# A change to a kernel

A Trainium2 kernel in raw Bass. Each change is traced through the code before it is run; then its result is given, and at the end why.

## The inputs

From the reference program:

~~~python
D_MODEL = 1024
BATCH = 1
SEQ = 512
DEPTH = 1
CHUNK = 64
NORM_EPS = 1e-6
GDN_HEADS = 4
GDN_DK = 64
GDN_DV = 64
GDN_CONV = 4
DIFF_HEADS = 4
DIFF_DV = 64
DIFF_DQK = DIFF_DV // 2
Q_BLOCK = 128
SGU_GROUPS = 4
SGU_DG = 64
SGU_LEN = 128
SWA_HEADS = 4
SWA_KV_HEADS = 2
SWA_DH = 64
WINDOW = 128
WIN_CHUNKS = WINDOW // CHUNK
N_EXPERTS = 16
N_EXPERT_GROUPS = 4
EXPERTS_PER_GROUP = N_EXPERTS // N_EXPERT_GROUPS
TOP_K = 2
D_EXPERT = 512
GDN_W = GDN_HEADS * GDN_DV
DIFF_W = DIFF_HEADS * DIFF_DV
SGU_W = SGU_GROUPS * SGU_DG
SWA_W = SWA_HEADS * SWA_DH
SWA_KV_W = SWA_KV_HEADS * SWA_DH
D_MIX = GDN_W + DIFF_W + SGU_W + SWA_W
GDN_QKV = 2 * GDN_HEADS * GDN_DK + GDN_W
DIFF_QK = DIFF_HEADS * 2 * DIFF_DQK
SPLIT_SIZES = (GDN_QKV, GDN_W, GDN_HEADS, GDN_HEADS, DIFF_QK, DIFF_QK, DIFF_W, 2 * SGU_W, SWA_W, SWA_KV_W, SWA_KV_W)
D_IN = sum(SPLIT_SIZES)
kernel_name = "hybrid_parallel_heads_moe_encoder"
~~~

The reference program's inputs, by name, type and shape:

~~~text
x: float32 [1, 512, 1024]
c: float32 [1, 1024]
norm1: float32 [1, 1024]
norm2: float32 [1, 1024]
w_ada: float32 [1, 1024, 6144]
b_ada: float32 [1, 6144]
w_in: float32 [1, 1024, 2824]
b_in: float32 [1, 2824]
w_out: float32 [1, 1024, 1024]
b_out: float32 [1, 1024]
conv_w: float32 [1, 4, 768]
a_log: float32 [1, 4]
dt_bias: float32 [1, 4]
gdn_norm: float32 [1, 64]
lam_q1: float32 [1, 32]
lam_k1: float32 [1, 32]
lam_q2: float32 [1, 32]
lam_k2: float32 [1, 32]
diff_norm: float32 [1, 64]
sgu_norm: float32 [1, 4, 64]
sgu_w: float32 [1, 4, 128, 128]
sgu_b: float32 [1, 4, 128]
sinks: float32 [1, 4]
router_w: float32 [1024, 16]
router_b: float32 [16]
w_gate: float32 [1, 16, 1024, 512]
w_up: float32 [1, 16, 1024, 512]
w_down: float32 [1, 16, 512, 1024]
final_norm: float32 [1024]
~~~

## The kernel

This version passes the check below. Parts that the changes do not touch are left out, as marked.

~~~python
import math
import numpy as np
import concourse.bass as bass
from concourse import mybir
F32 = mybir.dt.float32
I32 = mybir.dt.int32
ALU = mybir.AluOpType
ACT = mybir.ActivationFunctionType
AX = mybir.AxisListType
P = 128
D = 1024
SEQ = 512
T = SEQ // P
K = D // P
CHUNK = 64
H = 4
DH = 64
E = 16
F = 512
D_IN = 2824
EPS = 1e-6
LAM_INIT = 0.8 - 0.6 * math.exp(0.0)
NEG = 1e30
KB = 1024
BASE = 16512
C_QKV, C_GATE, C_BQ, C_BK, C_BV, C_UV, C_DQ, C_DK, C_DV = 0, 768, 1032, 1288, 1544, 1800, 2312, 2568, 2696
INPUTS = ["x", "c", "norm1", "norm2", "w_ada", "b_ada", "w_in", "b_in", "w_out", "b_out", "conv_w", "a_log",
# ... lines 28 to 73 left out
def attention_units():
    return [("diff", t, h) for t in range(T) for h in range(H)] + [("swa", t, h) for t in range(T) for h in range(H)]
def slopes():
    s = [2.0 ** (-8.0 * (i + 1) / 8) for i in range(8)]
    return s[0::2], s[1::2]
def build(nc, a, out):
# ... lines 80 to 88 left out
    def sem(name):
        if name not in sems:
            sems[name] = nc.alloc_semaphore(name)
        return sems[name]
    product_ready = sem("product_ready")
    banks_read = {"act": sem("banks_read_by_scalar"), "dve": sem("banks_read_by_vector")}
    def at(name, shape, dt, kb):
        t = nc.alloc_sbuf_tensor_at(name, [P] + shape, dt, offset=BASE + int(kb * KB))
        assert BASE + kb * KB + math.prod(shape) * 4 <= 229344, name
        return t.ap()
    x = at("x", [T, D], F32, 0)
    mod2 = at("mod2", [4, D], F32, 16)
# ... lines 101 to 111 left out
    W = 114
# ... lines 113 to 128 left out
    AT = at("AT", [T, H, P], F32, 142)
# ... lines 130 to 134 left out
    R = at("R", [T, H, P], F32, 190)
    kT = at("kT", [T, H, P], F32, 32)
    qT = at("qT", [T, H, P], F32, 40)
    WT = at("WT", [T, H, P], F32, 150)
# ... lines 139 to 141 left out
    U = at("U", [T, H, DH], F32, 174)
# ... lines 143 to 146 left out
    S = at("S", [H, DH], F32, 52)
# ... lines 148 to 155 left out
    bobc = at("bobc", [D], F32, 110)
    n2bc = at("n2bc", [D], F32, 130)
    junk1k = at("junk1k", [D], F32, 110)
    junk_last = at("junk_last", [D], F32, 40)
    before = at("before", [P], F32, 76)
    sixteen = [at(f"sixteen{i}", [T, E], F32, 72 + 0.25 * i) for i in range(16)]
    sq = at("sq", [2 * H * DH], F32, 194)
# ... lines 163 to 165 left out
    oT = at("oT", [K, SEQ], F32, 64)
    ytmp = [at(f"ytmp{i}", [512], F32, 104 + 2 * i) for i in range(2)]
    h2_ring = [at(f"h2_ring{i}", [D], F32, 96 + 4 * i) for i in range(2)]
    h2T = at("h2T", [K, SEQ], F32, 80)
    off = [198.0]
    def small(name, shape, dt=F32):
        n = math.prod(shape) * 4 / KB
        off[0] = math.ceil(off[0] * 32) / 32
        off[0] += n
        return at(name, shape, dt, off[0] - n)
# ... lines 176 to 183 left out
    ss = small("ss", [T])
    rs = small("rs", [T])
# ... lines 186 to 214 left out
    wtok = small("wtok", [2, T])
    eps = small("eps", [1])
# ... lines 217 to 225 left out
    xgT = [at(f"xgT{b}", [K, P], F32, 40 + 4 * b) for b in range(2)]
    gated = [at(f"gated{b}", [F], F32, 48 + 2 * b) for b in range(2)]
    he = [at(f"he{b}", [F], F32, 52 + 2 * b) for b in range(2)]
    heT = [at(f"heT{b}", [4, P], F32, 56 + 2 * b) for b in range(2)]
    yo = [at(f"yo{b}", [D], F32, 64 + 4 * b) for b in range(2)]
    yb = [at(f"yb{b}", [2, D], F32, 80 + 8 * b) for b in range(2)]
    ym = at("ym", [D], F32, 72)
    fbc = at("fbc", [D], F32, 76)
    fout = [at(f"fout{b}", [D], F32, 32 + 4 * b) for b in range(2)]
    h2_dram = nc.dram_tensor("h2_rows", [SEQ, D], F32).ap()
    y_dram = nc.dram_tensor("expert_rows", [2 * SEQ, D], F32).ap()
    in_slot = at("in_slot", [2, T, P], F32, 64)
# ... lines 238 to 242 left out
    def wait_product(eng, *name):
        eng.wait_ge(product_ready, number[name] + 1)
    def wait_read(eng, *name):
        eng.wait_ge(banks_read[order[number[name]][1]], reader_count[number[name]])
    def chain(eng, step):
        count = {}
        def link(ins, signal=step):
            count[signal] = count.get(signal, 0) + 1
            ins.then_inc(signal, 1)
            eng.wait_ge(signal, count[signal])
        return link
    def nth(eng, scale, r, p, j, plus):
        v = r * (E * scale) + p * (2 * scale) + (j * scale + plus)
        return v if isinstance(v, int) else eng.snap(v)
    def nth_of_half(eng, scale, r, p, j, plus):
        v = r * (E // 2 * scale) + p * scale + (j // 2 * scale + plus)
        return v if isinstance(v, int) else eng.snap(v)
    def in_steps(eng, r, first, step, last):
        first(r)
        with eng.Fori(0, E // 2 - 1) as p:
            for j in (1, 2):
                step(r, p, j)
        last(r)
    def over_heads(v, n):
        return v.unsqueeze(2).to_broadcast([P, H, n])
    def per_head(m):
        return m.unsqueeze(1).to_broadcast([P, H, m.shape[-1]])
    psum = nc.alloc_psum_tensor("psum", [P, 8, 512], F32).ap()
    def bank(*name):
        return psum[:, number[name] % 8]
    def row(v):
        return v.partition_broadcast(P)
    w_ada = a["w_ada"][0].rearrange("(p j) n -> p j n", j=8)
# ... lines 276 to 284 left out
    logits_, scores, sel, mask, one1, one2, m16, u16, v16, sel2 = sixteen[:10]
# ... lines 286 to 292 left out
    with nc.Block() as block:
        @block.sync
        def _(sp):
# ... lines 296 to 305 left out
            for g in range(2):
                for kv in range(2):
                    c0 = C_DQ + (2 * kv + g) * DH
                    sp.dma_start(bcol[DH * kv:DH * kv + DH, 10 + g:11 + g], b_in[c0:c0 + DH].unsqueeze(1), allow_slow_non_contiguous=True).then_inc(sem("ld_bcol"), 16)
            sp.dma_start(bcol[:, 12:13], b_in[C_DK:C_DK + P].unsqueeze(1), allow_slow_non_contiguous=True).then_inc(sem("ld_bcol"), 16)
            sp.dma_start(w_qkv, w_in[:, :, 0:768]).then_inc(sem("ld_w0"), 16)
            for i in range(4):
                sp.dma_start(convc[:, :, i], a["conv_w"][0, i].rearrange("(c p) -> p c", p=P), allow_slow_non_contiguous=True).then_inc(sem("ld_conv"), 16)
            for nm, dst in (("a_log", alog), ("dt_bias", dtb), ("sinks", sink), ("gdn_norm", gnorm), ("diff_norm", dnorm)):
                sp.dma_start(dst, row(a[nm][0])).then_inc(sem("ld_small"), 16)
            for i, nm in enumerate(("lam_q1", "lam_k1", "lam_q2", "lam_k2")):
                sp.dma_start(lam4[:, i], row(a[nm][0])).then_inc(sem("ld_small"), 16)
            sp.dma_start(sgb, a["sgu_b"][0].rearrange("g p -> p g"), allow_slow_non_contiguous=True).then_inc(sem("ld_small"), 16)
            sp.dma_start(snorm, row(a["sgu_norm"][0].rearrange("g c -> (g c)"))).then_inc(sem("ld_small"), 16)
            sp.dma_start(rb, row(a["router_b"])).then_inc(sem("ld_small"), 16)
            sp.dma_start(rw, a["router_w"].rearrange("(k p) e -> p k e", p=P)).then_inc(sem("ld_small"), 16)
            sp.wait_ge(sem("acc_ready"), 4)
# ... lines 323 to 330 left out
            for i, (_, c0, n, o) in enumerate(zt_parts):
                sp.dma_start(btm[:, o:o + n], row(b_in[c0:c0 + n])).then_inc(sem("ld_btm"), 16)
            for b in range(4, 20):
                if b == 8:
# ... lines 335 to 346 left out
            sp.wait_ge(sem("biases"), 1)
            sp.dma_start(bobc, row(a["b_out"][0])).then_inc(sem("ld_bo"), 16)
            wait_read(sp, "mix", H - 1)
            sp.dma_start(w_o[1], w_out[:, :, 512:1024]).then_inc(sem("ld_wo"), 16)
            sp.dma_start(n2bc, row(a["norm2"][0])).then_inc(sem("ld_n2"), 16)
            def load_expert(b, e, i):
                for n, (nm, used, at_) in enumerate((("w_gate", "gate_made", i + 1), ("w_up", "up_made", i + 1), ("w_down", "y_made", i * 2 + 2))):
                    src = a[nm][0, bass.ds(e, 1)].rearrange("o (k p) n -> p (o k) n", p=P)
                    sp.wait_ge(sem(used), sp.snap(at_))
                    sp.dma_start(w_exp[b][n], src).then_inc(sem(f"ld_{nm}{b}"), 16)
            def expert_pass(r):
                with sp.Fori(0, E // 2) as p:
                    for b in range(2):
                        load_expert(b, p * 2 + b, r * 16 + p * 2 + b)
            for t in range(T):
                sp.wait_ge(sem("h2_ready"), t + 1)
                sp.dma_start(h2_dram[P * t:P * t + P], h2_ring[t % 2]).then_inc(sem(f"st_h2{t % 2}"), 16)
            sp.wait_ge(sem("st_h20"), 32)
            sp.wait_ge(sem("st_h21"), 32)
            expert_pass(0)
            sp.wait_ge(sem("rounds_ready"), 1)
            n_rounds = sp.value_load(rounds[0:1, 0:1], min_val=1, max_val=4)
            with sp.If(n_rounds > 1):
                with sp.Fori(1, n_rounds) as r:
                    expert_pass(r)
            sp.dma_start(fbc, row(a["final_norm"])).then_inc(sem("ld_fn"), 16)
            sp.wait_ge(sem("all_scattered"), 1)
            for t in range(T):
                if t >= 2:
                    sp.wait_ge(sem("yb_used"), t - 1)
                sp.dma_start(yb[t % 2], y_dram.rearrange("(t p k) d -> t p k d", p=P, k=2)[t]).then_inc(sem(f"ld_yb{t % 2}"), 16)
                if t >= 1:
                    sp.wait_ge(sem("out_ready"), t)
                    sp.dma_start(out[0, P * (t - 1):P * t], fout[(t - 1) % 2]).then_inc(sem(f"st_out{(t - 1) % 2}"), 16)
            sp.wait_ge(sem("out_ready"), T)
            sp.dma_start(out[0, P * (T - 1):P * T], fout[(T - 1) % 2]).then_inc(sem(f"st_out{(T - 1) % 2}"), 16)
            for i in range(2):
                sp.wait_ge(sem(f"st_out{i}"), 16 * T // 2)
        @block.gpsimd
        def _(gp):
            link = chain(gp, sem("pool_step"))
            g = nc.gpsimd
            def keep(m, pattern, base, cm, fill=0.0, op=ALU.is_ge):
                link(g.affine_select(out=m, in_=m, pattern=pattern, compare_op=op, fill=fill, base=base, channel_multiplier=cm))
# ... lines 391 to 413 left out
            def scale_heads(o, t, rs_, gain, signal):
                o4 = o.rearrange("p (h d) -> p h d", d=DH)
                link(g.tensor_tensor(o4, o4, over_heads(rs_[:, t], DH), ALU.mult))
                g.tensor_tensor(o4, o4, gain, ALU.mult).then_inc(signal, 1)
# ... lines 418 to 470 left out
            link(g.iota(pair, [[1, 2], [2 * P, T]], base=-4 * SEQ * 2, channel_multiplier=2, allow_small_or_imprecise_dtypes=True))
            g.iota(gw, [[0, T], [-1, 4]], base=4, channel_multiplier=0, allow_small_or_imprecise_dtypes=True).then_inc(sem("router_consts"), 1)
            link(g.memset(before, 1.0))
            g.affine_select(out=before, in_=before, pattern=[[1, P]], compare_op=ALU.is_ge, fill=0.0, base=-1,
# ... lines 475 to 479 left out
            gp.wait_ge(sem("st_h21"), 32)
            last_token, last_pair = gp.to_reg(SEQ - 1), gp.to_reg(2 * SEQ - 1)
            def gather(b):
                g.indirect_dma_start(xg[b], None, h2_dram, bass.IndirectOffsetOnAxis(idx_g[b], 0),
                                     bounds_check=last_token, oob_is_err=False).then_inc(sem(f"ld_xg{b}"), 16)
            def gather_next(r, p, j):
                b = j % 2
                gp.wait_ge(sem(f"idx_ready{b}"), nth_of_half(gp, 1, r, p, j, 2))
                gp.sem_inc(sem("gather_turn"), 1)
                gather(b)
            def scatter(r, p, j):
                b = j % 2
                done = nth_of_half(gp, 16, r, p, j, 16)
                gp.wait_ge(sem("y_read_act"), nth(gp, 1, r, p, j, 2))
                gp.wait_ge(sem("y_read_dve"), nth(gp, 1, r, p, j, 2))
                gp.sem_inc(sem("scatter_turn"), 1)
                g.indirect_dma_start(y_dram, bass.IndirectOffsetOnAxis(idx_s[b], 0), yo[b], None,
                                     bounds_check=last_pair, oob_is_err=False).then_inc(sem(f"scattered{b}"), 16)
                gp.wait_ge(sem(f"scattered{b}"), done)
                gp.sem_inc(sem(f"slot_free{b}"), 1)
# ... lines 500 to 503 left out
            def first(r):
                gather_next(r, 0, 0)
                gather_next(r, 0, 1)
            def step(r, p, j):
                gather_next(r, p, j + 1)
                scatter(r, p, j - 1)
            def last(r):
                scatter(r, 0, E - 2)
                scatter(r, 0, E - 1)
# ... lines 513 to 524 left out
        def _(pe):
            made = [0]
            mm, tr = nc.tensor.matmul, nc.tensor.transpose
            def begin(*name):
                n = number[name]
                assert n == made[0], (name, order[made[0]])
                made[0] += 1
                if n >= 8:
                    pe.wait_ge(banks_read[order[n - 8][1]], reader_count[n - 8])
                return psum[:, n % 8]
            def done(ins):
                ins.then_inc(product_ready, 1)
            def four(ps, t, lhs, rhs):
                for h in range(H):
                    last = mm(ps[:, P * h:P * h + P], lhs[:, t, h], rhs[:, t, h], start=True, stop=True)
                return last
            def modulation(b):
                ps = begin("mod", b)
                pe.wait_ge(sem("acc_ready"), b + 1)
                n = 512 if b < 4 else 256
                done(mm(ps[:, 0:n], ones, acc_ring[b % 2][:, 0:n], start=True, stop=True))
# ... lines 546 to 702 left out
            def key_blocks(n):
                kind, t, _ = units[n]
                return list(range(t + 1)) if kind == "diff" else list(range(0 if t else 1, 2))
            def transposed(n):
                ps = begin("pT", n)
                if units[n][0] == "diff":
                    pe.wait_ge(sem("p_ready"), n + 1)
                    p_ = pc[n % 2]
                else:
                    pe.wait_ge(sem("exp_ready"), 2 * n + 1)
                    p_ = p_sb[n % 2][0]
                for i, b in enumerate(key_blocks(n)):
                    last = tr(ps[:, P * i:P * i + P], p_[:, P * b:P * b + P], ident)
                done(last)
            def times_values(n):
                kind, t, h = units[n]
                blocks = key_blocks(n)
                ps = begin("pv", n)
                wait_read(pe, "pT", n)
                for i, b in enumerate(blocks):
                    v = bv[:, b, DH * h:DH * h + DH] if kind == "diff" else dv[:, t - 1 + b, DH * (h // 2):DH * (h // 2) + DH]
                    last = mm(ps[:, 0:DH], pT[n % 2][:, i], v, start=i == 0, stop=i == len(blocks) - 1)
                done(last)
# ... lines 726 to 756 left out
            wait_read(pe, "oT", T - 1, 0)
            wait_read(pe, "oT", T - 1, 1)
            pe.wait_ge(sem("ld_small"), 16 * 13)
            for t in range(T + 2):
# ... lines 761 to 774 left out
                if t >= 2:
                    u = t - 2
                    wait_read(pe, "h2T", u, 0)
                    wait_read(pe, "h2T", u, 1)
                    ps = begin("logit", u)
                    for k in range(K):
# ... lines 781 to 795 left out
            done(last)
            for who in ("act", "dve"):
                pe.wait_ge(banks_read[who], seen[who])
            for s, n in (("gate_made", 2), ("up_made", 2), ("y_made", 4)):
                pe.sem_inc(sem(s), n)
            def transpose_rows(r, p, j):
                b = j % 2
                pe.wait_ge(sem(f"ld_xg{b}"), nth_of_half(pe, 16, r, p, j, 16))
                pe.wait_ge(sem("xT_act"), nth(pe, 1, r, p, j, 1))
                pe.wait_ge(sem("xT_dve"), nth(pe, 1, r, p, j, 1))
                for k in range(K):
                    last = tr(psum[:, k // 4, P * (k % 4):P * (k % 4) + P], xg[b][:, P * k:P * k + P], ident)
                    if k % 4 == 3:
                        last.then_inc(sem("xT_made"), 1)
            def gate(r, p, j):
                b = j % 2
                pe.wait_ge(sem("xT_act"), nth(pe, 1, r, p, j, 2))
                pe.wait_ge(sem("xT_dve"), nth(pe, 1, r, p, j, 2))
                pe.wait_ge(sem(f"ld_w_gate{b}"), nth_of_half(pe, 16, r, p, j, 16))
                pe.wait_ge(sem("silu_made"), nth(pe, 1, r, p, j, 1))
                for k in range(K):
                    last = mm(psum[:, 2], xgT[b][:, k], w_exp[b][0][:, k], start=k == 0, stop=k == K - 1)
                last.then_inc(sem("gate_made"), 1)
            def up(r, p, j):
                b = j % 2
                pe.wait_ge(sem(f"ld_w_up{b}"), nth_of_half(pe, 16, r, p, j, 16))
                pe.wait_ge(sem("he_made"), nth(pe, 1, r, p, j, 1))
                for k in range(K):
                    last = mm(psum[:, 3], xgT[b][:, k], w_exp[b][1][:, k], start=k == 0, stop=k == K - 1)
                last.then_inc(sem("up_made"), 1)
            def transpose_hidden(r, p, j):
                b = j % 2
                pe.wait_ge(sem("he_made"), nth(pe, 1, r, p, j, 2))
                pe.wait_ge(sem("heT_copied"), nth(pe, 1, r, p, j, 1))
                for k in range(4):
                    last = tr(psum[:, 4, P * k:P * k + P], he[b][:, P * k:P * k + P], ident)
                last.then_inc(sem("heT_made"), 1)
            def down(r, p, j):
                b = j % 2
                pe.wait_ge(sem(f"ld_w_down{b}"), nth_of_half(pe, 16, r, p, j, 16))
                pe.wait_ge(sem("heT_copied"), nth(pe, 1, r, p, j, 2))
                pe.wait_ge(sem("y_read_act"), nth(pe, 1, r, p, j, 1))
                pe.wait_ge(sem("y_read_dve"), nth(pe, 1, r, p, j, 1))
                for n in range(2):
                    for k in range(4):
                        last = mm(psum[:, 5 + n], heT[b][:, k], w_exp[b][2][:, k, 512 * n:512 * n + 512], start=k == 0, stop=k == 3)
                    last.then_inc(sem("y_made"), 1)
            def first(r):
                transpose_rows(r, 0, 0)
                gate(r, 0, 0)
                up(r, 0, 0)
                transpose_rows(r, 0, 1)
            def step(r, p, j):
                gate(r, p, j)
                transpose_hidden(r, p, j - 1)
                up(r, p, j)
                transpose_rows(r, p, j + 1)
                down(r, p, j - 1)
            def last(r):
                gate(r, 0, E - 1)
                transpose_hidden(r, 0, E - 2)
                up(r, 0, E - 1)
                down(r, 0, E - 2)
                transpose_hidden(r, 0, E - 1)
                down(r, 0, E - 1)
# ... lines 861 to 867 left out
        def _(act):
            link = chain(act, sem("scalar_step"))
            A = nc.scalar.activation
            def copied(dst, name, view, func=ACT.Copy, **kw):
                wait_product(act, *name)
                link(A(dst, view, func, **kw), banks_read["act"])
            def rsqrt(dst, src, scale, signal):
                link(A(dst, src, ACT.Ln, bias=eps[:, 0:1], scale=scale))
                link(A(dst, dst, ACT.Exp, scale=-0.5), signal)
            def head_squares(which, t, o):
                for h in range(H):
                    link(A(junk_head, o[:, DH * h:DH * h + DH], ACT.Square, accum_out=head_ss[which][:, t, h:h + 1]))
            def head_rsqrt(which, t):
                rsqrt(head_ss[which][:, t], head_ss[which][:, t], 1.0 / DH, sem(f"rs_{which}"))
# ... lines 882 to 934 left out
            def heads(*name):
                return bank(*name).rearrange("p (h n) -> p h n", h=H)
# ... lines 937 to 980 left out
            for t in range(T + 1):
                if t < T:
                    act.wait_ge(sem("x1_ready"), 2 * t + 2)
                    link(A(junk1k, x[:, t], ACT.Square, accum_out=ss[:, t:t + 1]))
                    rsqrt(rs[:, t:t + 1], ss[:, t:t + 1], 1.0 / D, sem("rs2_ready"))
                if t >= 1:
                    copied(h2T[:, 4:8, P * (t - 1):P * t], ("h2T", t - 1, 1), bank("h2T", t - 1, 1).rearrange("p (k n) -> p k n", k=4))
            wait_read(act, "logit", T - 1)
            link(A(scores, scores, ACT.Exp, scale=-1.0), sem("exp_logits"))
            for s in ("xT_act", "silu_made", "heT_copied", "y_read_act"):
                act.sem_inc(sem(s), 1)
            def copy_rows(r, p, j):
                act.wait_ge(sem("xT_made"), nth(act, 2, r, p, j, 1))
                A(xgT[j % 2][:, 0:4], psum[:, 0].rearrange("p (k n) -> p k n", n=P), ACT.Copy).then_inc(sem("xT_act"), 1)
            def silu(r, p, j):
                act.wait_ge(sem("gate_made"), nth(act, 1, r, p, j, 3))
                A(gated[j % 2], psum[:, 2], ACT.Silu).then_inc(sem("silu_made"), 1)
            def copy_hidden(r, p, j):
                act.wait_ge(sem("heT_made"), nth(act, 1, r, p, j, 1))
                A(heT[j % 2], psum[:, 4].rearrange("p (k n) -> p k n", n=P), ACT.Copy).then_inc(sem("heT_copied"), 1)
            def copy_y(r, p, j):
                b = j % 2
                act.wait_ge(sem("y_made"), nth(act, 2, r, p, j, 5))
                act.wait_ge(sem(f"slot_free{b}"), nth_of_half(act, 1, r, p, j, 1))
                A(yo[b][:, 0:512], psum[:, 5], ACT.Copy).then_inc(sem("y_read_act"), 1)
            def first(r):
                copy_rows(r, 0, 0)
                silu(r, 0, 0)
                copy_rows(r, 0, 1)
            def step(r, p, j):
                silu(r, p, j)
                copy_hidden(r, p, j - 1)
                copy_rows(r, p, j + 1)
                copy_y(r, p, j - 1)
            def last(r):
                silu(r, 0, E - 1)
                for j in (E - 2, E - 1):
                    copy_hidden(r, 0, j)
                    copy_y(r, 0, j)
            in_steps(act, 0, first, step, last)
            act.wait_ge(sem("rounds_ready"), 1)
            n_rounds = act.value_load(rounds[0:1, 0:1], min_val=1, max_val=4)
# ... lines 1023 to 1025 left out
            for t in range(T):
                act.wait_ge(sem("x2_ready"), t + 1)
                link(A(junk_last, x[:, t], ACT.Square, accum_out=ss[:, t:t + 1]))
                rsqrt(rs[:, t:t + 1], ss[:, t:t + 1], 1.0 / D, sem("rs3_ready"))
        @block.vector
        def _(dve):
            link = chain(dve, sem("vector_step"))
            v = nc.vector
            TT, TS, STT = v.tensor_tensor, v.tensor_scalar, v.scalar_tensor_tensor
            def read(ins):
                link(ins, banks_read["dve"])
            def conv(c):
                wait_read(dve, "zf", c)
                if c == 0:
                    dve.wait_ge(sem("ld_conv"), 64)
                if c >= 2:
                    dve.wait_ge(sem("silu_done"), c - 1)
                y = cring[c % 2]
                link(TS(y, zpad[:, c, 0:SEQ], convc[:, c, 0:1], None, ALU.mult))
                for i in range(1, 4):
                    ins = STT(y, zpad[:, c, i:i + SEQ], convc[:, c, i:i + 1], y, ALU.mult, ALU.add)
                    link(ins, sem("conv_ready") if i == 3 else sem("vector_step"))
# ... lines 1048 to 1132 left out
            def heads(*name):
                return bank(*name).rearrange("p (h n) -> p h n", h=H)
# ... lines 1135 to 1193 left out
            def spread(n):
                kind, t, h = units[n]
                return kind, t, h, slice(0, P * (t + 1)) if kind == "diff" else slice(0 if t else P, 256), mx[:, n % 4]
            def maxima(n):
                kind, t, h, cols, m8 = spread(n)
                for m in range(2 if kind == "diff" else 1):
                    wait_product(dve, "score", n, m)
                    bias = bias_diff[:, h, P * (3 - t):] if kind == "diff" else bias_swa[:, h, cols]
                    read(v.tensor_tensor_reduce(out=s_sb[n % 2][m][:, cols], in0=bank("score", n, m)[:, cols], in1=bias,
                                                scale=32 ** -0.5 if kind == "diff" else DH ** -0.5, scalar=-3e38,
                                                op0=ALU.add, op1=ALU.max, accum_out=m8[:, m:m + 1]))
                if kind == "swa":
                    link(TT(m8[:, 0:1], m8[:, 0:1], sink[:, h:h + 1], ALU.max))
                link(TS(m8[:, 2:4], m8[:, 0:2], -1.0, None, ALU.mult), sem("max_ready"))
# ... lines 1208 to 1220 left out
            def outputs(n):
                kind, t, h, cols, m8 = spread(n)
                c0 = (256 if kind == "diff" else 768) + DH * h
                wait_product(dve, "pv", n)
                read(TS(o_tm[:, t, c0:c0 + DH], bank("pv", n)[:, 0:DH], m8[:, 6:7], None, ALU.mult))
# ... lines 1226 to 1232 left out
            for t in range(T):
                wait_product(dve, "oT", t, 0)
                read(v.tensor_copy(oT[:, 0:4, P * t:P * t + P], bank("oT", t, 0).rearrange("p (k n) -> p k n", k=4)))
            dve.wait_ge(sem("x_biased"), T)
            dve.wait_ge(sem("ld_n2"), 16)
            link(STT(mod2[:, 2], mod2[:, 2], 1.0, n2bc, ALU.add, ALU.mult))
            for t in range(T + 2):
# ... lines 1240 to 1245 left out
                if 1 <= t <= T:
                    wait_product(dve, "h2T", t - 1, 0)
                    read(v.tensor_copy(h2T[:, 0:4, P * (t - 1):P * t], bank("h2T", t - 1, 0).rearrange("p (k n) -> p k n", k=4)))
                if t < T:
                    dve.wait_ge(sem("rs2_ready"), t + 1)
                    if t >= 2:
                        wait_product(dve, "h2T", t - 2, 1)
                        dve.wait_ge(sem(f"st_h2{t % 2}"), 16)
                    hr = h2_ring[t % 2]
# ... lines 1255 to 1275 left out
            def first_best(dst, val, weight, c, tmp, n):
                link(v.tensor_reduce(c, val, AX.X, ALU.max))
                link(TT(tmp, val, c.unsqueeze(2).to_broadcast([P, T, n]), ALU.is_equal))
                link(TT(tmp, tmp, weight, ALU.mult))
                link(v.tensor_reduce(c, tmp, AX.X, ALU.max))
                link(TT(dst, tmp, c.unsqueeze(2).to_broadcast([P, T, n]), ALU.is_equal))
            first_best(best, gs, gw, col[0], eq, 4)
            link(TS(geq, best, NEG, -NEG, ALU.mult, ALU.add))
            m4 = m16.rearrange("p t (g e) -> p t g e", e=4)
            for t in range(T):
                link(TT(m4[:, t], s4[:, t], best[:, t].unsqueeze(2).to_broadcast([P, 4, 4]), ALU.mult))
                link(TT(m4[:, t], m4[:, t], geq[:, t].unsqueeze(2).to_broadcast([P, 4, 4]), ALU.add))
            first_best(one1, m16, eweight, col[0], u16, E)
            link(STT(sel2, one1, -NEG, m16, ALU.mult, ALU.add))
            first_best(one2, sel2, eweight, col[0], u16, E)
# ... lines 1291 to 1322 left out
            link(TS(tablef, bank("table")[:, 0:80], 8.0 * SEQ, None, ALU.add))
            read(v.tensor_copy(table, tablef))
            link(TS(tokens, table, 1, None, ALU.logical_shift_right))
            for s in ("xT_dve", "he_made", "y_read_dve"):
                dve.sem_inc(sem(s), 1)
            def gather_indices(r, p, j):
                v.tensor_copy(idx_g[j % 2], tokens[:, bass.ds(nth(dve, 1, r, p, j, 0), 1)]).then_inc(sem(f"idx_ready{j % 2}"), 1)
            def copy_rows(r, p, j):
                dve.wait_ge(sem("xT_made"), nth(dve, 2, r, p, j, 2))
                v.tensor_copy(xgT[j % 2][:, 4:8], psum[:, 1].rearrange("p (k n) -> p k n", n=P)).then_inc(sem("xT_dve"), 1)
                gather_indices(r, p, j + 2)
            def hidden(r, p, j):
                b = j % 2
                dve.wait_ge(sem("silu_made"), nth(dve, 1, r, p, j, 2))
                dve.wait_ge(sem("up_made"), nth(dve, 1, r, p, j, 3))
                TT(he[b], gated[b], psum[:, 3], ALU.mult).then_inc(sem("he_made"), 1)
            def copy_y(r, p, j):
                b = j % 2
                dve.wait_ge(sem(f"slot_free{b}"), nth_of_half(dve, 1, r, p, j, 1))
                v.tensor_copy(idx_s[b], table[:, bass.ds(nth(dve, 1, r, p, j, 0), 1)])
                dve.wait_ge(sem("y_made"), nth(dve, 2, r, p, j, 6))
                v.tensor_copy(yo[b][:, 512:1024], psum[:, 6]).then_inc(sem("y_read_dve"), 1)
            def first(r):
                copy_rows(r, 0, 0)
                hidden(r, 0, 0)
                copy_rows(r, 0, 1)
            def step(r, p, j):
                hidden(r, p, j)
                copy_rows(r, p, j + 1)
                copy_y(r, p, j - 1)
            def last(r):
                hidden(r, 0, E - 1)
                copy_y(r, 0, E - 2)
                copy_y(r, 0, E - 1)
            for j in range(2):
                gather_indices(0, 0, j)
            in_steps(dve, 0, first, step, last)
            n_rounds = dve.value_load(rounds[0:1, 0:1], min_val=1, max_val=4)
            with dve.If(n_rounds > 1):
                with dve.Fori(1, n_rounds) as r:
                    in_steps(dve, r, first, step, last)
            def store_tile(t):
                dve.wait_ge(sem("rs3_ready"), t + 1)
                if t == 0:
                    dve.wait_ge(sem("ld_fn"), 16)
                if t >= 2:
                    dve.wait_ge(sem(f"st_out{t % 2}"), 16)
                link(STT(fout[t % 2], x[:, t], rs[:, t:t + 1], fbc, ALU.mult, ALU.mult), sem("out_ready"))
            for t in range(T + 1):
                if t == T:
                    store_tile(t - 1)
                    break
                dve.wait_ge(sem(f"ld_yb{t % 2}"), 16 * (t // 2 + 1))
                link(TS(ym, yb[t % 2][:, 0], wtok[:, 0, t:t + 1], None, ALU.mult))
                link(STT(ym, yb[t % 2][:, 1], wtok[:, 1, t:t + 1], ym, ALU.mult, ALU.add), sem("yb_used"))
                link(TT(ym, ym, mod2[:, 3], ALU.mult))
                link(TT(x[:, t], x[:, t], ym, ALU.add), sem("x2_ready"))
                if t >= 1:
                    store_tile(t - 1)
def kernel(**inputs):
    from concourse import bacc
    from concourse.bass_utils import run_bass_kernel_spmd
    nc = bacc.Bacc("TRN2", target_bir_lowering=False, num_devices=1)
    arrays = {f"in_{n}": np.ascontiguousarray(inputs[n]) for n in INPUTS}
    aps = {n: nc.dram_tensor(f"in_{n}", arrays[f"in_{n}"].shape, mybir.dt.from_np(arrays[f"in_{n}"].dtype),
                             kind="ExternalInput").ap() for n in INPUTS}
    out = nc.dram_tensor("out_y", (1, SEQ, D), F32, kind="ExternalOutput").ap()
    build(nc, aps, out)
    return run_bass_kernel_spmd(nc, [arrays], core_ids=[0]).results[0]["out_y"]
~~~

## The check

Each version is built for the chip and then run in the instruction-level simulator with its race detector on. The run must end, and the outputs must be finite and agree with the reference within bounds. A version can fail by a data race, a semaphore race, a deadlock, NaN or inf, wrong values, a read of memory that it has not written, or a refusal by the build. The simulator fills memory that was never written with NaN and refuses most reads of bytes that still belong to an earlier tile.

## Change 1, to the kernel above

~~~diff
--- before.py
+++ after.py
@@ -156,7 +156,7 @@
     bobc = at("bobc", [D], F32, 110)
     n2bc = at("n2bc", [D], F32, 130)
     junk1k = at("junk1k", [D], F32, 110)
-    junk_last = at("junk_last", [D], F32, 40)
+    junk_last = at("junk_last", [D], F32, 72)
     before = at("before", [P], F32, 76)
     sixteen = [at(f"sixteen{i}", [T, E], F32, 72 + 0.25 * i) for i in range(16)]
     sq = at("sq", [2 * H * DH], F32, 194)
@@ -228,10 +228,9 @@
     he = [at(f"he{b}", [F], F32, 52 + 2 * b) for b in range(2)]
     heT = [at(f"heT{b}", [4, P], F32, 56 + 2 * b) for b in range(2)]
     yo = [at(f"yo{b}", [D], F32, 64 + 4 * b) for b in range(2)]
-    yb = [at(f"yb{b}", [2, D], F32, 80 + 8 * b) for b in range(2)]
-    ym = at("ym", [D], F32, 72)
+    yb = [at(f"yb{t}", [2, D], F32, 102 + 8 * t) for t in range(T)]
     fbc = at("fbc", [D], F32, 76)
-    fout = [at(f"fout{b}", [D], F32, 32 + 4 * b) for b in range(2)]
+    fout = [at(f"fout{t}", [D], F32, 32 + 4 * t) for t in range(T)]
     h2_dram = nc.dram_tensor("h2_rows", [SEQ, D], F32).ap()
     y_dram = nc.dram_tensor("expert_rows", [2 * SEQ, D], F32).ap()
     in_slot = at("in_slot", [2, T, P], F32, 64)
@@ -349,39 +348,42 @@
             wait_read(sp, "mix", H - 1)
             sp.dma_start(w_o[1], w_out[:, :, 512:1024]).then_inc(sem("ld_wo"), 16)
             sp.dma_start(n2bc, row(a["norm2"][0])).then_inc(sem("ld_n2"), 16)
-            def load_expert(b, e, i):
-                for n, (nm, used, at_) in enumerate((("w_gate", "gate_made", i + 1), ("w_up", "up_made", i + 1), ("w_down", "y_made", i * 2 + 2))):
+            def load_expert(b, e, i, wait=True):
+                for n, (nm, used) in enumerate((("w_gate", "gate_made"), ("w_up", "up_made"), ("w_down", "y_made"))):
                     src = a[nm][0, bass.ds(e, 1)].rearrange("o (k p) n -> p (o k) n", p=P)
-                    sp.wait_ge(sem(used), sp.snap(at_))
+                    if wait:
+                        sp.wait_ge(sem(used), sp.snap(i + 1))
                     sp.dma_start(w_exp[b][n], src).then_inc(sem(f"ld_{nm}{b}"), 16)
-            def expert_pass(r):
-                with sp.Fori(0, E // 2) as p:
+            def load_rest(r):
+                with sp.Fori(0, E // 2 - 1) as p:
                     for b in range(2):
-                        load_expert(b, p * 2 + b, r * 16 + p * 2 + b)
+                        load_expert(b, p * 2 + (b + 2), r * E + p * 2 + (b + 2))
+            wait_read(sp, "oT", T - 1, 0)
+            wait_read(sp, "oT", T - 1, 1)
+            load_expert(0, 0, 0, wait=False)
             for t in range(T):
                 sp.wait_ge(sem("h2_ready"), t + 1)
                 sp.dma_start(h2_dram[P * t:P * t + P], h2_ring[t % 2]).then_inc(sem(f"st_h2{t % 2}"), 16)
             sp.wait_ge(sem("st_h20"), 32)
             sp.wait_ge(sem("st_h21"), 32)
-            expert_pass(0)
+            load_expert(1, 1, 1, wait=False)
+            load_rest(0)
             sp.wait_ge(sem("rounds_ready"), 1)
             n_rounds = sp.value_load(rounds[0:1, 0:1], min_val=1, max_val=4)
             with sp.If(n_rounds > 1):
                 with sp.Fori(1, n_rounds) as r:
-                    expert_pass(r)
-            sp.dma_start(fbc, row(a["final_norm"])).then_inc(sem("ld_fn"), 16)
+                    for b in range(2):
+                        load_expert(b, b, r * E + b)
+                    load_rest(r)
             sp.wait_ge(sem("all_scattered"), 1)
             for t in range(T):
-                if t >= 2:
-                    sp.wait_ge(sem("yb_used"), t - 1)
-                sp.dma_start(yb[t % 2], y_dram.rearrange("(t p k) d -> t p k d", p=P, k=2)[t]).then_inc(sem(f"ld_yb{t % 2}"), 16)
-                if t >= 1:
-                    sp.wait_ge(sem("out_ready"), t)
-                    sp.dma_start(out[0, P * (t - 1):P * t], fout[(t - 1) % 2]).then_inc(sem(f"st_out{(t - 1) % 2}"), 16)
-            sp.wait_ge(sem("out_ready"), T)
-            sp.dma_start(out[0, P * (T - 1):P * T], fout[(T - 1) % 2]).then_inc(sem(f"st_out{(T - 1) % 2}"), 16)
-            for i in range(2):
-                sp.wait_ge(sem(f"st_out{i}"), 16 * T // 2)
+                sp.dma_start(yb[t], y_dram.rearrange("(t p k) d -> t p k d", p=P, k=2)[t]).then_inc(sem(f"ld_yb{t}"), 16)
+                if t == 0:
+                    sp.dma_start(fbc, row(a["final_norm"])).then_inc(sem("ld_fn"), 16)
+            for t in range(T):
+                sp.wait_ge(sem("out_ready"), t + 1)
+                sp.dma_start(out[0, P * t:P * t + P], fout[t]).then_inc(sem("st_out"), 16)
+            sp.wait_ge(sem("st_out"), 16 * T)
         @block.gpsimd
         def _(gp):
             link = chain(gp, sem("pool_step"))
@@ -490,8 +492,7 @@
             def scatter(r, p, j):
                 b = j % 2
                 done = nth_of_half(gp, 16, r, p, j, 16)
-                gp.wait_ge(sem("y_read_act"), nth(gp, 1, r, p, j, 2))
-                gp.wait_ge(sem("y_read_dve"), nth(gp, 1, r, p, j, 2))
+                gp.wait_ge(sem("y_read"), nth(gp, 1, r, p, j, 2))
                 gp.sem_inc(sem("scatter_turn"), 1)
                 g.indirect_dma_start(y_dram, bass.IndirectOffsetOnAxis(idx_s[b], 0), yo[b], None,
                                      bounds_check=last_pair, oob_is_err=False).then_inc(sem(f"scattered{b}"), 16)
@@ -796,21 +797,18 @@
             done(last)
             for who in ("act", "dve"):
                 pe.wait_ge(banks_read[who], seen[who])
-            for s, n in (("gate_made", 2), ("up_made", 2), ("y_made", 4)):
-                pe.sem_inc(sem(s), n)
+            for s in ("gate_made", "up_made", "y_made"):
+                pe.sem_inc(sem(s), 2)
             def transpose_rows(r, p, j):
                 b = j % 2
                 pe.wait_ge(sem(f"ld_xg{b}"), nth_of_half(pe, 16, r, p, j, 16))
-                pe.wait_ge(sem("xT_act"), nth(pe, 1, r, p, j, 1))
-                pe.wait_ge(sem("xT_dve"), nth(pe, 1, r, p, j, 1))
+                pe.wait_ge(sem("xT_copied"), nth(pe, 1, r, p, j, 1))
                 for k in range(K):
                     last = tr(psum[:, k // 4, P * (k % 4):P * (k % 4) + P], xg[b][:, P * k:P * k + P], ident)
-                    if k % 4 == 3:
-                        last.then_inc(sem("xT_made"), 1)
+                last.then_inc(sem("xT_made"), 1)
             def gate(r, p, j):
                 b = j % 2
-                pe.wait_ge(sem("xT_act"), nth(pe, 1, r, p, j, 2))
-                pe.wait_ge(sem("xT_dve"), nth(pe, 1, r, p, j, 2))
+                pe.wait_ge(sem("xT_copied"), nth(pe, 1, r, p, j, 2))
                 pe.wait_ge(sem(f"ld_w_gate{b}"), nth_of_half(pe, 16, r, p, j, 16))
                 pe.wait_ge(sem("silu_made"), nth(pe, 1, r, p, j, 1))
                 for k in range(K):
@@ -834,12 +832,11 @@
                 b = j % 2
                 pe.wait_ge(sem(f"ld_w_down{b}"), nth_of_half(pe, 16, r, p, j, 16))
                 pe.wait_ge(sem("heT_copied"), nth(pe, 1, r, p, j, 2))
-                pe.wait_ge(sem("y_read_act"), nth(pe, 1, r, p, j, 1))
-                pe.wait_ge(sem("y_read_dve"), nth(pe, 1, r, p, j, 1))
+                pe.wait_ge(sem("y_read"), nth(pe, 1, r, p, j, 1))
                 for n in range(2):
                     for k in range(4):
                         last = mm(psum[:, 5 + n], heT[b][:, k], w_exp[b][2][:, k, 512 * n:512 * n + 512], start=k == 0, stop=k == 3)
-                    last.then_inc(sem("y_made"), 1)
+                last.then_inc(sem("y_made"), 1)
             def first(r):
                 transpose_rows(r, 0, 0)
                 gate(r, 0, 0)
@@ -982,27 +979,22 @@
                 if t < T:
                     act.wait_ge(sem("x1_ready"), 2 * t + 2)
                     link(A(junk1k, x[:, t], ACT.Square, accum_out=ss[:, t:t + 1]))
-                    rsqrt(rs[:, t:t + 1], ss[:, t:t + 1], 1.0 / D, sem("rs2_ready"))
+                    link(A(rs[:, t:t + 1], ss[:, t:t + 1], ACT.Sqrt, bias=eps[:, 0:1], scale=1.0 / D), sem("rms2_ready"))
                 if t >= 1:
                     copied(h2T[:, 4:8, P * (t - 1):P * t], ("h2T", t - 1, 1), bank("h2T", t - 1, 1).rearrange("p (k n) -> p k n", k=4))
             wait_read(act, "logit", T - 1)
             link(A(scores, scores, ACT.Exp, scale=-1.0), sem("exp_logits"))
-            for s in ("xT_act", "silu_made", "heT_copied", "y_read_act"):
+            for s in ("xT_copied", "silu_made", "heT_copied"):
                 act.sem_inc(sem(s), 1)
             def copy_rows(r, p, j):
-                act.wait_ge(sem("xT_made"), nth(act, 2, r, p, j, 1))
-                A(xgT[j % 2][:, 0:4], psum[:, 0].rearrange("p (k n) -> p k n", n=P), ACT.Copy).then_inc(sem("xT_act"), 1)
+                act.wait_ge(sem("xT_made"), nth(act, 1, r, p, j, 1))
+                A(xgT[j % 2], psum[:, 0:2].rearrange("p b (k n) -> p (b k) n", n=P), ACT.Copy).then_inc(sem("xT_copied"), 1)
             def silu(r, p, j):
                 act.wait_ge(sem("gate_made"), nth(act, 1, r, p, j, 3))
                 A(gated[j % 2], psum[:, 2], ACT.Silu).then_inc(sem("silu_made"), 1)
             def copy_hidden(r, p, j):
                 act.wait_ge(sem("heT_made"), nth(act, 1, r, p, j, 1))
                 A(heT[j % 2], psum[:, 4].rearrange("p (k n) -> p k n", n=P), ACT.Copy).then_inc(sem("heT_copied"), 1)
-            def copy_y(r, p, j):
-                b = j % 2
-                act.wait_ge(sem("y_made"), nth(act, 2, r, p, j, 5))
-                act.wait_ge(sem(f"slot_free{b}"), nth_of_half(act, 1, r, p, j, 1))
-                A(yo[b][:, 0:512], psum[:, 5], ACT.Copy).then_inc(sem("y_read_act"), 1)
             def first(r):
                 copy_rows(r, 0, 0)
                 silu(r, 0, 0)
@@ -1011,12 +1003,10 @@
                 silu(r, p, j)
                 copy_hidden(r, p, j - 1)
                 copy_rows(r, p, j + 1)
-                copy_y(r, p, j - 1)
             def last(r):
                 silu(r, 0, E - 1)
                 for j in (E - 2, E - 1):
                     copy_hidden(r, 0, j)
-                    copy_y(r, 0, j)
             in_steps(act, 0, first, step, last)
             act.wait_ge(sem("rounds_ready"), 1)
             n_rounds = act.value_load(rounds[0:1, 0:1], min_val=1, max_val=4)
@@ -1026,7 +1016,7 @@
             for t in range(T):
                 act.wait_ge(sem("x2_ready"), t + 1)
                 link(A(junk_last, x[:, t], ACT.Square, accum_out=ss[:, t:t + 1]))
-                rsqrt(rs[:, t:t + 1], ss[:, t:t + 1], 1.0 / D, sem("rs3_ready"))
+                link(A(rs[:, t:t + 1], ss[:, t:t + 1], ACT.Sqrt, bias=eps[:, 0:1], scale=1.0 / D), sem("rms3_ready"))
         @block.vector
         def _(dve):
             link = chain(dve, sem("vector_step"))
@@ -1247,7 +1237,8 @@
                     wait_product(dve, "h2T", t - 1, 0)
                     read(v.tensor_copy(h2T[:, 0:4, P * (t - 1):P * t], bank("h2T", t - 1, 0).rearrange("p (k n) -> p k n", k=4)))
                 if t < T:
-                    dve.wait_ge(sem("rs2_ready"), t + 1)
+                    dve.wait_ge(sem("rms2_ready"), t + 1)
+                    link(v.reciprocal(rs[:, t:t + 1], rs[:, t:t + 1]))
                     if t >= 2:
                         wait_product(dve, "h2T", t - 2, 1)
                         dve.wait_ge(sem(f"st_h2{t % 2}"), 16)
@@ -1281,10 +1272,9 @@
                 link(TT(dst, tmp, c.unsqueeze(2).to_broadcast([P, T, n]), ALU.is_equal))
             first_best(best, gs, gw, col[0], eq, 4)
             link(TS(geq, best, NEG, -NEG, ALU.mult, ALU.add))
-            m4 = m16.rearrange("p t (g e) -> p t g e", e=4)
-            for t in range(T):
-                link(TT(m4[:, t], s4[:, t], best[:, t].unsqueeze(2).to_broadcast([P, 4, 4]), ALU.mult))
-                link(TT(m4[:, t], m4[:, t], geq[:, t].unsqueeze(2).to_broadcast([P, 4, 4]), ALU.add))
+            s4, m4 = (m.rearrange("p t (g e) -> p (t g) e", e=4) for m in (sel, m16))
+            link(TT(m4, s4, best.rearrange("p t g -> p (t g)").unsqueeze(2).to_broadcast([P, 4 * T, 4]), ALU.mult))
+            link(TT(m4, m4, geq.rearrange("p t g -> p (t g)").unsqueeze(2).to_broadcast([P, 4 * T, 4]), ALU.add))
             first_best(one1, m16, eweight, col[0], u16, E)
             link(STT(sel2, one1, -NEG, m16, ALU.mult, ALU.add))
             first_best(one2, sel2, eweight, col[0], u16, E)
@@ -1323,37 +1313,36 @@
             link(TS(tablef, bank("table")[:, 0:80], 8.0 * SEQ, None, ALU.add))
             read(v.tensor_copy(table, tablef))
             link(TS(tokens, table, 1, None, ALU.logical_shift_right))
-            for s in ("xT_dve", "he_made", "y_read_dve"):
+            for s in ("he_made", "y_read"):
                 dve.sem_inc(sem(s), 1)
             def gather_indices(r, p, j):
                 v.tensor_copy(idx_g[j % 2], tokens[:, bass.ds(nth(dve, 1, r, p, j, 0), 1)]).then_inc(sem(f"idx_ready{j % 2}"), 1)
-            def copy_rows(r, p, j):
-                dve.wait_ge(sem("xT_made"), nth(dve, 2, r, p, j, 2))
-                v.tensor_copy(xgT[j % 2][:, 4:8], psum[:, 1].rearrange("p (k n) -> p k n", n=P)).then_inc(sem("xT_dve"), 1)
+            def next_indices(r, p, j):
+                dve.wait_ge(sem("xT_made"), nth(dve, 1, r, p, j, 1))
                 gather_indices(r, p, j + 2)
             def hidden(r, p, j):
                 b = j % 2
                 dve.wait_ge(sem("silu_made"), nth(dve, 1, r, p, j, 2))
                 dve.wait_ge(sem("up_made"), nth(dve, 1, r, p, j, 3))
                 TT(he[b], gated[b], psum[:, 3], ALU.mult).then_inc(sem("he_made"), 1)
-            def copy_y(r, p, j):
+            def gated_y(r, p, j):
                 b = j % 2
                 dve.wait_ge(sem(f"slot_free{b}"), nth_of_half(dve, 1, r, p, j, 1))
                 v.tensor_copy(idx_s[b], table[:, bass.ds(nth(dve, 1, r, p, j, 0), 1)])
-                dve.wait_ge(sem("y_made"), nth(dve, 2, r, p, j, 6))
-                v.tensor_copy(yo[b][:, 512:1024], psum[:, 6]).then_inc(sem("y_read_dve"), 1)
+                dve.wait_ge(sem("y_made"), nth(dve, 1, r, p, j, 3))
+                TT(yo[b], psum[:, 5:7].rearrange("p b n -> p (b n)"), mod2[:, 3], ALU.mult).then_inc(sem("y_read"), 1)
             def first(r):
-                copy_rows(r, 0, 0)
+                next_indices(r, 0, 0)
                 hidden(r, 0, 0)
-                copy_rows(r, 0, 1)
+                next_indices(r, 0, 1)
             def step(r, p, j):
                 hidden(r, p, j)
-                copy_rows(r, p, j + 1)
-                copy_y(r, p, j - 1)
+                next_indices(r, p, j + 1)
+                gated_y(r, p, j - 1)
             def last(r):
                 hidden(r, 0, E - 1)
-                copy_y(r, 0, E - 2)
-                copy_y(r, 0, E - 1)
+                gated_y(r, 0, E - 2)
+                gated_y(r, 0, E - 1)
             for j in range(2):
                 gather_indices(0, 0, j)
             in_steps(dve, 0, first, step, last)
@@ -1362,21 +1351,16 @@
                 with dve.Fori(1, n_rounds) as r:
                     in_steps(dve, r, first, step, last)
             def store_tile(t):
-                dve.wait_ge(sem("rs3_ready"), t + 1)
+                dve.wait_ge(sem("rms3_ready"), t + 1)
                 if t == 0:
                     dve.wait_ge(sem("ld_fn"), 16)
-                if t >= 2:
-                    dve.wait_ge(sem(f"st_out{t % 2}"), 16)
-                link(STT(fout[t % 2], x[:, t], rs[:, t:t + 1], fbc, ALU.mult, ALU.mult), sem("out_ready"))
+                link(v.reciprocal(rs[:, t:t + 1], rs[:, t:t + 1]))
+                link(STT(fout[t], x[:, t], rs[:, t:t + 1], fbc, ALU.mult, ALU.mult), sem("out_ready"))
             for t in range(T + 1):
-                if t == T:
-                    store_tile(t - 1)
-                    break
-                dve.wait_ge(sem(f"ld_yb{t % 2}"), 16 * (t // 2 + 1))
-                link(TS(ym, yb[t % 2][:, 0], wtok[:, 0, t:t + 1], None, ALU.mult))
-                link(STT(ym, yb[t % 2][:, 1], wtok[:, 1, t:t + 1], ym, ALU.mult, ALU.add), sem("yb_used"))
-                link(TT(ym, ym, mod2[:, 3], ALU.mult))
-                link(TT(x[:, t], x[:, t], ym, ALU.add), sem("x2_ready"))
+                if t < T:
+                    dve.wait_ge(sem(f"ld_yb{t}"), 16)
+                    link(STT(x[:, t], yb[t][:, 0], wtok[:, 0, t:t + 1], x[:, t], ALU.mult, ALU.add))
+                    link(STT(x[:, t], yb[t][:, 1], wtok[:, 1, t:t + 1], x[:, t], ALU.mult, ALU.add), sem("x2_ready"))
                 if t >= 1:
                     store_tile(t - 1)
 def kernel(**inputs):
~~~

### Trace

1. The diff, hunk by hunk:
   - `junk_last` moves from 40 to 72 KiB.
   - `yb` becomes four tiles at 102 + 8t, `ym` goes, and `fout` becomes four tiles at 32 + 4t.
   - SP: `load_expert` gains `wait`, expert 0 loads after the `oT` reads and expert 1 after the h2 stores. `load_rest` handles 2..15. The tail uses `ld_yb0..3` and one `st_out`, and `fbc` loads later.
   - Pool: scatter waits on `y_read`.
   - PE: seeds are 2,2,2, and `xT_made` and `y_made` rise once per expert.
   - Act: one copy of banks 0 and 1 signals `xT_copied`, `copy_y` goes, and Sqrt replaces `rsqrt` in two places.
   - DVE: reciprocals, a flattened `m4`, `next_indices`, `gated_y` over banks 5 and 6 times `mod2[:, 3]`, and a shorter final sum.

2. Tail addresses in KiB. `fout` fills 32-48 and meets `xgT` at 40-48. `junk_last` fills 72-76 over `sixteen`, `fbc` 76-80, `yb` 102-134. `fout` and `junk_last` are written only after `ld_yb*` or `x2_ready`, and `yb` only after `all_scattered`. Every scatter follows `y_read`, which follows the down products, which follow all reads of `xgT` and the weights. The setting of `all_scattered` is left out and unchanged. The new tiles do not overlap each other, so the tail reuse is ordered.

3. Expert load counts. `gate_made` is seeded with 2. `load_rest(0)` at p=0,b=0 loads expert 2 and waits for 3, so gate 0 is done. At p=3,b=1 it is expert 9, waiting for 10, which is gates 0..7. At p=6,b=1 it is expert 15, waiting for 16, gates 0..13. `y_made` now rises once per expert from 2, so expert 15 waits for 16, downs 0..13. Round 1, b=0: i=16 waits for 17, gates 0..14, with slot 0 last read by expert 14. All experts are loaded once, in slot order. Each semaphore `ld_*{b}` has one load in flight, since the reuse wait implies that PE consumed the previous one.

4. What did the removed wait on experts 0 and 1 protect? Formerly `gate_made >= 1` came from PE after `pe.wait_ge(banks_read[who], seen[who])`, so after the routing products. Now expert 1 waits for `st_h20` and `st_h21` at 32, all four h2 rows stored. By then the tiles that feed h2 are finished: `ytmp` (104-108), `junk1k` (110-114), `n2bc` (130-134), `h2_ring` (96-104). `h2T` at 80-96 and `sixteen` at 72-76 are still live, and both lie below 102, where two 48 KiB experts ending at 198 would begin.

5. Expert 0 is loaded earlier, after both `oT` reads of the last tile. Is its slot free there? The output products, `n2bc`, `ytmp` and `h2_ring` are still to be used. The addresses of `w_exp` and `w_o` are among the left-out weight lines. A slot at 150-198 would hold only tiles of the earlier phases: `WT` 150-158, `U` at 174, `R` 190-198, `sq` 194-196. A slot at 102 would collide with `h2_ring[1]`. The printed lines cannot decide which; nothing printed establishes an overlap. It remains the main uncertainty.

6. Can SP block there? `w_o[1]` and `n2bc` are already issued before the wait on `oT`, and those copies need nothing SP issues later. h2 stores follow. No cycle arises.

7. Row transposes. PE expert 0: `xT_copied >= 1` is met by Act's seed. Eight transposes fill banks 0 and 1, and the last raises `xT_made` to 1. The Trainium skill's tensor engine page says matmuls complete in program order, so the last increment covers both banks. Act waits for 1, copies [P,8,128] and raises to 2; gate waits for 2. Expert 7 uses 8, 8 and 9; expert 15 uses 16, 16 and 17. Copy 9 overwrites `xgT[1]` after transpose 9, which follows `up(8)` and thus `up(7)` on PE. Closed.

8. DVE `next_indices`: at j=0 it waits for `xT_made` 1, so gather 0 has landed and `idx_g[0]` and `xg[0]` are consumed. It then writes the index for 2. Copying is no longer part of DVE's wait, but the gather overwrites `xg`, not `xgT`.

9. Down and scatter. Expert 0: `down` needs `y_read >= 1` (seed), then `y_made` becomes 3. DVE waits for 3, writes `yo[0]`, and `y_read` becomes 2; scatter waits for 2. Expert 7: 8, then 10, 9, 9. Expert 15: 16, 18, 17, 17. The retained `slot_free{b}` wait now covers all 1024 columns of `yo[b]`. Act reads neither bank 5 nor 6, so the banks have only PE and DVE, alternating.

10. Operands of `gated_y`: banks 5 and 6 flatten to [P,1024] contiguous, one tensor input from PSUM and `mod2[:, 3]` from SBUF. That respects the PSUM page's limit of one PSUM tensor input for VectorE. `mod2` keeps 16-32 to itself. Its ada writers are left out; its PSUM products were read before PE's closing `banks_read` wait, which precedes any real `y_made`.

11. Arithmetic: (y·g)·w0 + (y'·g)·w1 + x equals the old sum by commuting. STT computes `yb*wtok + x`, and the first STT is linked before the second. `x2_ready` rises once per tile.

12. Norms. Sqrt(ss/D + eps) then reciprocal gives the old factor. Act links Sqrt after Square, DVE waits `rms2_ready >= t+1`, links the reciprocal and only then uses `rs`. Act meanwhile writes another column. In the tail DVE issues tile 1's sum, then `store_tile(0)` waits `rms3_ready >= 1`; at t=4 it stores tile 3. Act depends only on `x2_ready`, so this terminates.

13. Routing view. `sel` and `m16` become [P,16,4], with `best` and `geq` flattened in the same (t g) order, so element (t,g,e) meets best(t,g). The earlier binding of `s4` is in a left-out score line; `sel` is consistent with its use. Winners stay and the others become -1e30, as before.

14. Output semaphores: four stores raise `st_out` to 64, and the sole wait is for 64, so mixed partial increments cannot satisfy it early. `ld_fn` is issued after `yb[0]`, before the output waits, so `store_tile(0)` is served.

15. Weighing. Counts, PSUM banks and the tail close on every trip. The riskiest new access is the early DMA of expert 0, guarded by `wait_read(sp, "oT", T - 1, 0)` and its partner for half 1. It closes if slot 0 is the upper half, which the separate, later load of expert 1 fits; the address line itself is unseen. No printed line yields a fault, so a pass is forecast, with a race on the weight slot as the alternative.

Verdict before the run: it passes the check (chance of passing: 81 in 100).

### Result

The version failed with a data race.

~~~text
RaceCondition: Single-core race (core 0)
WRITE(w_exp10_211) without proper synchronization with prior op READ(h2_ring1_151) which is PE instruction #1122, but this WRITE is only synchronized with PE instructions through #1105. The current op is SDMA packets on HWDGE queue of SP (qSPDynamicHW) engines 0,1,2,3,4,5,6,7,8,9,10,11,12,13,14,15 (#91 on engine 0).
Prior Instruction I-2592 :  PE Matmult wait:S[banks_read_by_scalar]>=143 out=[dt.float32@psum_set:[[4096, 128], [1, 128]]] in=[dt.float32@ident_153_set:[[128, 128], [1, 128]], dt.float32@h2_ring1_151_set+512:[[1024, 128], [1, 128]]] start_tensor_calc=True stop_tensor_calc=True is_transpose=True tile_size=(128, 128) tile_position=(0, 0) 
Current Instruction I-400 :  SP DMACopy wait:S[st_h21]>=32 out=[dt.float32@w_exp10_211_set:[[4096, 128], [512, 8], [1, 512]]] in=[dt.float32@in_w_gate_set+524288:[[512, 128], [65536, 8], [1, 512]]] queue=qSPDynamicHW mode=Copy oob_is_err=True cce_op=AluOpType.bypass single_packet=False ant_dge_precooked=True  update:S[ld_w_gate1]+=16
~~~

## Trying a fix

The write is `load_expert(1, 1, 1, wait=False)` filling `w_exp[1][0]` (`in_w_gate` at +524288, expert 1). The unordered read is a PE transpose at `h2_ring1` +512 elements: 2 KiB into a tile at 100 KiB, so at 102 KiB, the first transpose of half 1 of an h2T product. The write's wait is `st_h21` at 32; 143 belongs to the PE read. That wait shows the stores have read the rows, not that PE, a separate reader after `h2_ready`, has. PE is known only through #1105, short of #1122. The change replaced the wait for `gate_made`, whose seed followed every h2T product. The repair must supply PE's completion of `("h2T", T - 1, 1)`, the last ring read. Waiting before expert 1 keeps both early loads; expert 0's load precedes this write and was not reported.

~~~diff
--- before.py
+++ after.py
@@ -367,4 +367,5 @@
             sp.wait_ge(sem("st_h20"), 32)
             sp.wait_ge(sem("st_h21"), 32)
+            wait_product(sp, "h2T", T - 1, 1)
             load_expert(1, 1, 1, wait=False)
             load_rest(0)
~~~

`product_ready` rises in PE order, so the count for the last half-1 product covers every transpose of both ring tiles. `ytmp`, `junk1k` and `n2bc` are finished before the last h2 row is ready. PE needs no SP work beyond the h2 stores to reach that product, so no cycle is added, and no semaphore total changes. The remaining risk is a fault hidden behind this one: likely an unseen tile in the slot, the unseen earlier binding of `s4`, or the new tail. Chance of passing: 88 in 100.

The patched version passed the check.

The patched version passed, so the added order closes the reported race and nothing behind it failed the check; it was not run on a chip. The patch cures the fault and keeps both early loads. Expert 1's three loads can no longer overlap the last tile's transposes. That `product_ready` wait also holds back `w_up` and `w_down`, which likely lie above the ring. That the read is the "first transpose of half 1" rests on left-out PE lines.

## Why change 1 failed

Each ring tile has two readers: the SP store to `h2_dram` and the PE transposes. A DMA that overwrites the tile has to be ordered after both, and the store's semaphore counts only the first.

Before the change, expert 1's `w_gate` load waited for `gate_made` to reach 2 (`i + 1` with i = 1). PE first raised it, by 2, after its `banks_read` waits behind the routing products; `wait=False` dropped that protection.

Matmuls complete in program order, as step 7 cites, so waiting for the last product covers the earlier transposes too.

A chip could be harmed (not run): the skill's architecture overview calls unsynchronised concurrent access to the same memory a real hazard. Weights could replace normalised rows before they are transposed.

The trace in hindsight. Step 4 went wrong. It declared the tiles that feed h2 "finished" and named "`h2_ring` (96-104)" among them, because all rows were stored. Its `gate_made >= 1` was the old wait of expert 0 alone; expert 1 waited for 2. The printed DVE code shows the second reader: from t = 2 it waits for `wait_product(dve, "h2T", t - 2, 1)` as well as `st_h2` before it uses `h2_ring[t % 2]` again.

Step 4 also placed the experts from 102 KiB while the ring ends at 104, so its own numbers overlapped. Step 5 noticed that "a slot at 102 would collide with `h2_ring[1]`", but asked this only of expert 0. Step 15 then gave the upper half to slot 0, which leaves the lower one to expert 1, and took the later load as a fit without returning to the collision. Six contiguous 16 KiB weight tiles below the small tiles at 198 have to start at or below 102, so one of the slots reaches the ring under that layout. The counts in steps 3, 7 and 9 hold on recounting.

To carry over. When a load is moved ahead of an old wait, list every earlier reader and writer of the bytes it overwrites, and match each to a wait or an explicit drain, kept or added, that orders the load after it, directly or through other waits. A DMA store's semaphore says nothing about TensorE transposes of the same tile that its engine had not waited for, directly or through other waits, before it issued the store.
